# A change to a kernel

A Trainium2 kernel in Tile. Each change is traced through the code before it is run; then its result is given, and at the end why.

## The inputs

From the reference program:

~~~python
D_MODEL = 1024
BATCH = 1
SEQ = 1024
DEPTH = 1
RWKV_HEADS = 8
RWKV_HD = 64
RWKV_W = RWKV_HEADS * RWKV_HD
DECAY_LORA = 64
ICLR_LORA = 64
VRES_LORA = 32
GATE_LORA = 128
LNX_EPS = 64e-5
SB_HEADS = 8
SB_HD = 64
SB_W = SB_HEADS * SB_HD
SB_BLOCK = 128
MEM_LEN = 256
MEM_HEADS = 4
MEM_HD = 128
MEM_W = MEM_HEADS * MEM_HD
N_BRANCH = 3
BRANCH_W = 512
D_FF = 2816
CONV_W = 3
NORM_EPS = 1e-6
RWKV_SPLITS = (RWKV_W, RWKV_W, RWKV_W, DECAY_LORA, ICLR_LORA, GATE_LORA)
RWKV_COLS = sum(RWKV_SPLITS)
IN_COLS = RWKV_COLS + 3 * SB_W + MEM_W + N_BRANCH * D_MODEL
kernel_name = "hybrid_rwkv7_stickbreak_memxattn_convffn"
~~~

The reference program's inputs, by name, type and shape:

~~~text
x: float32 [1, 1024, 1024]
mem: float32 [1, 256, 1024]
norm1_g: float32 [1, 1024]
w_in: float32 [1, 1024, 6912]
shift_mu: float32 [1, 1792]
decay_w0: float32 [1, 512]
decay_w2: float32 [1, 64, 512]
iclr_a0: float32 [1, 512]
iclr_a2: float32 [1, 64, 512]
gate_g2: float32 [1, 128, 512]
k_k: float32 [1, 512]
k_a: float32 [1, 512]
r_k: float32 [1, 8, 64]
lnx_g: float32 [1, 512]
lnx_b: float32 [1, 512]
vres_v0: float32 [0, 512]
vres_v1: float32 [0, 512, 32]
vres_v2: float32 [0, 32, 512]
sb_q_norm_g: float32 [1, 64]
sb_k_norm_g: float32 [1, 64]
mem_norm_g: float32 [1, 1024]
w_mem_kv: float32 [1, 1024, 1024]
mem_q_norm_g: float32 [1, 128]
mem_k_norm_g: float32 [1, 128]
w_branch: float32 [1, 3, 512, 1024]
w_out: float32 [1, 1024, 1024]
norm2_g: float32 [1, 1024]
w_up: float32 [1, 1024, 5632]
conv_w: float32 [1, 3, 5632]
conv_b: float32 [1, 5632]
w_down: float32 [1, 2816, 1024]
~~~

## The kernel

This version passes the check below. Parts that the changes do not touch are left out, as marked.

~~~python
import itertools
import math
from contextlib import ExitStack
import numpy as np
import concourse.bass as bass
import concourse.tile as tile
from concourse import mybir
from concourse._compat import with_exitstack
F32 = mybir.dt.float32
F32R = mybir.dt.float32r
BF16 = mybir.dt.bfloat16
AF = mybir.ActivationFunctionType
ALU = mybir.AluOpType
AX = mybir.AxisListType
T = 1024
D = 1024
C = 64
NC = T // C
NG = NC // 2
# ... lines 20 to 25 left out
PCOLS = {}
# ... lines 27 to 41 left out
class Trunk:
    def __init__(self, ctx, tc, I, out):
        self.ctx, self.tc, self.nc, self.I, self.out = ctx, tc, tc.nc, I, out
        self.uid = 0
        self.pin = False
    def nm(self, s):
        self.uid += 1
        return f"{s}_{self.uid}"
    def t4(self, tag="w4", dt=F32, n=1024):
        pool = self.pool_a if tag in ("A", "it") else self.pool_w
        return pool.tile([128, n], dt, name=self.nm(tag), tag=tag, bufs=self.bufs_w[tag])
    def ps(self, tag="g"):
        return self.pool_ps.tile([128, 512], F32, name=self.nm(tag), tag=tag, bufs=self.bufs_p[tag])
    def small(self, tag, shape, dt=F32, bufs=2):
        return self.pool_s.tile(shape, dt, name=self.nm(tag), tag=tag, bufs=bufs)
    def par(self, name, i=0, n=1):
        o, _ = PCOLS[name]
# ... lines 59 to 63 left out
    def split_raw(self, raw, hi, lo):
        self.nc.scalar.activation(hi, raw, AF.Copy)
# ... lines 66 to 72 left out
    def mm3(self, outs, w, x, first, last):
        for pi, (a, b) in enumerate(((0, 0), (0, 1), (1, 0))):
            for h, o in enumerate(outs):
                self.mmul(o, w[a], x[b][h], start=(first and pi == 0), stop=(last and pi == 2))
    def proj(self, src):
        w = self.split_w(src)
        out = [self.ps("mm"), self.ps("mm")]
# ... lines 80 to 89 left out
    def mmul(self, *a, **k):
        self.pinned(self.nc.tensor.matmul(*a, **k))
    def colsum(self, out, sq, ones, start=True, stop=True):
        for q in (0, 64):
            self.mmul(out[q : q + 64], sq[:, q : q + 64], ones, start=start, stop=stop)
    def setup(self):
# ... lines 96 to 101 left out
        self.pool_wt = E(tc.tile_pool(name="weights", bufs=2))
# ... lines 103 to 111 left out
        self.scr = self.pool_d.tile([4, NG, 128, 1024], F32, name="scr")
        self.mad = self.pool_d.tile([128, 64, 64], F32, name="mad")
        self.vd = self.pool_d.tile([2, 2, NG, 64, 4, 64], F32, name="vd")
        self.td = self.pool_d.tile([2, NG, 2, 64, 2, 128], F32, name="td")
# ... lines 116 to 123 left out
    def consts(self):
# ... lines 125 to 131 left out
        nc.vector.tensor_scalar(self.omm, self.par("mu", 0, 14), -1.0, 1.0, ALU.mult, ALU.add)
        self.omka = self.pool_c.tile([128, 4], F32, name="omka")
        nc.vector.tensor_scalar(self.omka, self.par("k_a", 0, 4), -1.0, 1.0, ALU.mult, ALU.add)
    def rsqrt(self, out, ss, n, scale, eps):
        nc = self.nc
        t = self.small("rs", [128, 16])
        nc.vector.tensor_scalar(t[:, :n], ss, scale, eps, ALU.mult, ALU.add)
        nc.gpsimd.tensor_tensor(out, t[:, :n], self.half[:, :n], ALU.pow)
    def startup(self):
# ... lines 141 to 143 left out
        for k in range(8):
            if k < 6 and k % 2 == 0:
                raww = self.load_w(self.I["w_in"][first[k // 2]])
            raw = self.t4("at")
# ... lines 148 to 150 left out
            nc.scalar.activation(hi, raw, AF.Copy, scale=self.par("g1", k))
            nc.vector.scalar_tensor_tensor(lo, raw, self.par("g1", k), hi.bitcast(F32), ALU.mult, ALU.subtract)
            self.xhi.append(hi)
            self.xlo.append(lo)
            if k < 6 and k % 2 == 0:
# ... lines 156 to 160 left out
                ws.append(self.split_raw(raww, hi, lo))
            sq = self.t4("qk")
            nc.scalar.activation(sq, raw, AF.Square)
            if k:
                nc.vector.tensor_tensor(sq, sq, sqs[-1], ALU.add)
            sqs.append(sq)
        nc.sync.dma_start(self.kon, self.I["kon"])
        self.lora = self.t4("A")
        nc.sync.dma_start(self.lora, self.I["lora"])
        self.seg = self.t4("A")
        nc.sync.dma_start(self.seg, self.I["seg"])
        self.xin = lambda k: [[t[k][:, h * 512 : (h + 1) * 512] for h in range(2)] for t in (self.xhi, self.xlo)]
        pps = [[self.ps(t), self.ps(t)] for t in ("mm", "mm", "g")]
        for k in range(8):
            ks = slice(k * 128, (k + 1) * 128)
            for w, pp in zip(ws, pps):
# ... lines 177 to 181 left out
        self.wa = self.shifted(12, "A", pps[0])
        nc.scalar.activation(self.wa[0:64], self.wa[0:64], AF.Tanh)
        self.sg = self.shifted(13, "A", pps[1])
        nc.scalar.activation(self.sg, self.sg, AF.Sigmoid)
        return self.shifted(4, "at", pps[2])
    def row_norm(self, sq):
        nc = self.nc
        pst = self.ps("g")
# ... lines 190 to 199 left out
        self.rex = self.t4("at")
        for j in range(8):
            nc.scalar.activation(self.rex[:, j * 128 : (j + 1) * 128], self.ones, AF.Copy, scale=self.rsc[:, j : j + 1])
    def row_spread(self):
        for h, pt in enumerate(self.bcast_heads(self.rex)):
            self.nc.scalar.activation(self.rbc[:, h * 512 : (h + 1) * 512], pt, AF.Copy)
    def shifted(self, ti, tag, pp=None):
# ... lines 207 to 212 left out
        nc.scalar.activation(tmp[:, 1:1024], pr[:, 0:1023], AF.Copy, scale=self.par("mu", ti))
        out = self.t4(tag)
        nc.vector.scalar_tensor_tensor(out, pr, self.omm[:, ti : ti + 1], tmp, ALU.mult, ALU.add)
# ... lines 216 to 224 left out
    def bcast_heads(self, ex):
        out = []
        for h in range(2):
            pt = self.ps("g")
            for j in range(4):
                self.transpose(pt[:, j * 128 : (j + 1) * 128], ex[:, (h * 4 + j) * 128 : (h * 4 + j + 1) * 128])
            out.append(pt)
        return out
    def head_ss(self, sq):
        nc = self.nc
        pst = self.ps("g")
# ... lines 236 to 245 left out
    def shift_item(self, ti, out, name):
        w = self.split_w(self.I["w_in"][ti])
        yield
        pp = [self.ps("mm"), self.ps("mm")]
# ... lines 250 to 256 left out
        out.append(self.shifted(ti, "at", pp))
        self.fresh.append(name)
# ... lines 259 to 262 left out
    def rwkv_prep(self, p, krv, need):
# ... lines 264 to 267 left out
        if p == 0:
            for _ in range(6):
# ... lines 270 to 273 left out
        for hs in halves:
            pa, pu = self.ps("g"), self.ps("g")
            self.mmul(pa, lora[64:128, cs], wa[64:128, hs], start=True, stop=True)
            self.mmul(pu, lora[0:64, cs], wa[0:64, hs], start=True, stop=True)
# ... lines 278 to 284 left out
        for _ in range(2):
            yield
        cc = Q = su
        nc.vector.tensor_tensor_scan(cc, self.seg, su, 0.0, ALU.mult, ALU.add)
        for _ in range(2):
            yield
        pst = self.head_ss(P)
        mx = self.small("rs", [128, 16])
# ... lines 293 to 296 left out
        for hs in halves:
            pgh = self.ps("g")
            self.mmul(pgh, lora[:, 512 + p * 128 : 512 + (p + 1) * 128], self.sg[:, hs], start=True, stop=True)
            nc.scalar.activation(g[:, hs], pgh, AF.Copy)
        nc.scalar.activation(P, cc, AF.Exp, scale=-EXPM, bias=self.offs[:, 0:1])
        pc = self.pc[p]
        nc.scalar.activation(pc, cc.rearrange("p (c s) -> p c s", c=NC)[:, :, 63], AF.Exp, scale=-EXPM)
        nc.scalar.activation(Q, cc, AF.Exp, scale=EXPM, bias=self.offs[:, 1:2])
        ex = self.expand_heads(inv, "it")
        for _ in range(3):
# ... lines 307 to 312 left out
        for h, hs in enumerate(halves):
            pt = self.ps("g")
            for j in range(4):
                self.transpose(pt[:, j * 128 : (j + 1) * 128], v[:, (h * 4 + j) * 128 : (h * 4 + j + 1) * 128])
            nc.scalar.activation(vt[:, hs], pt, AF.Copy)
        for c2 in range(2):
            for h2 in range(2):
                nc.scalar.dma_start(
                    self.vd[p // 2, h2, :, :, p % 2 * 2 + c2].rearrange("g s i -> s g i"),
                    vt[c2 * 64 : c2 * 64 + 64].rearrange("s (g h i) -> s g h i", g=NG, h=2)[:, :, h2])
        for _ in range(2):
            yield
        kk, b = k, a
        for hs, bc in zip(halves, self.bcast_heads(ex)):
            nc.vector.scalar_tensor_tensor(kk[:, hs], k[:, hs], self.par("k_k", p), bc, ALU.mult, ALU.mult)
        nc.vector.tensor_tensor(b, kk, a, ALU.mult)
        def chain(h):
            hs = halves[h]
            bk, ra = self.t4("qk"), self.t4("qk")
            bk4, ra4 = (x.rearrange("p (c u s) -> p c u s", c=8, u=2) for x in (bk, ra))
# ... lines 333 to 339 left out
            self.spill(p, h, 0, ra, nc.sync)
            return bk, ra
        def gram(h, f, bk, ra):
            mt = self.t4("at")
            mt4 = mt.rearrange("p (c h t) -> p c h t", c=4, h=2)
            pm = [self.ps("g"), self.ps("g")]
            for c in range(4):
                o = (f * 4 + c) * 128
                for h2 in range(2):
                    q = slice(h2 * 64, h2 * 64 + 64)
                    self.mmul(pm[h2][:, c * 128 : (c + 1) * 128], bk[q, o : o + 128], ra[q, o : o + 128], start=True, stop=True)
            for h2 in range(2):
                nc.vector.tensor_tensor(
                    mt4[:, :, h2], pm[h2].rearrange("p (c t) -> p c t", c=4),
                    self.mm_mask.unsqueeze(1).to_broadcast([128, 4, 128]), ALU.mult)
            g0 = h * 4 + f * 2
            nc.sync.dma_start(
                self.scr[p, g0 : g0 + 2, :, 512:1024].rearrange("g q c -> q g c"), mt.rearrange("q (g c) -> q g c", g=2))
            for h2 in range(2):
                i0 = p * 32 + h2 * 16 + h * 8 + f * 4
                nc.sync.dma_start(self.mad[i0 : i0 + 4].rearrange("c s t -> s c t"), mt4[64 - h2 * 64 : 128 - h2 * 64, :, h2, 64:128])
        def decayed(h, bk):
            bp = self.t4("it")
            nc.gpsimd.tensor_tensor(
                self.c8(bp), self.c8(bk), pc[:, h * 8 : h * 8 + 8].unsqueeze(2).to_broadcast([128, 8, 128]), ALU.mult)
            return bp
        def turned(h, bp):
            bt = self.t4("at")
            for f in range(2):
                pt = self.ps("g")
                for c in range(4):
                    self.transpose(pt[:, c * 128 : (c + 1) * 128], bp[:, (f * 4 + c) * 128 : (f * 4 + c + 1) * 128])
                nc.scalar.activation(bt[:, f * 512 : (f + 1) * 512], pt, AF.Copy)
            self.spill(p, h, 256, bt, nc.scalar)
        u0 = chain(0)
        bp = decayed(0, u0[0])
        for _ in range(2):
            yield
        bon = v
        for hs in halves:
            pb = self.ps("g")
            self.mmul(pb, self.blk, rk[:, hs], start=True, stop=True)
            nc.vector.tensor_tensor(bon[:, hs], pb, v[:, hs], ALU.mult)
        nc.vector.scalar_tensor_tensor(bon, bon, self.par("lnx_b", p), g, ALU.add, ALU.mult)
        nc.sync.dma_start(self.ggd[p, 1], bon)
        nc.scalar.activation(g, g, AF.Copy, scale=self.par("lnx_g", p))
        nc.scalar.dma_start(self.ggd[p, 0], g)
        for _ in range(4):
            yield
        gram(0, 0, *u0)
        yield
        gram(0, 1, *u0)
        u1 = chain(1)
        for _ in range(2):
            yield
        turned(0, bp)
        bp = decayed(1, u1[0])
        for _ in range(4):
            yield
        gram(1, 0, *u1)
        yield
        gram(1, 1, *u1)
        for _ in range(3):
            yield
        turned(1, bp)
        nc.gpsimd.dma_start(self.inst[p * 32 : p * 32 + 32], self.mad[p * 32 : p * 32 + 32])
        yield
    def inverse(self):
        nc = self.nc
        X = self.inst
        for s in range(1, 63):
            n = 63 - s
            tmp = self.t4("it")
            tv = tmp[:, : s * n].rearrange("p (j t) -> p j t", j=s)
            self.pinned(nc.vector.tensor_tensor(tv, X[:, 0:s, s : s + 1].to_broadcast([128, s, n]), X[:, s : s + 1, s + 1 : 64].to_broadcast([128, s, n]), ALU.mult))
            yield
            self.pinned(nc.vector.tensor_tensor(X[:, 0:s, s + 1 : 64], X[:, 0:s, s + 1 : 64], tv, ALU.add))
            yield
        nc.vector.memset(X.rearrange("p s t -> p (s t)")[:, 0 : 64 * 64 : 65], 1.0)
        for p in range(4):
            for h2 in range(2):
                for cc in range(2):
                    i0 = p * 32 + h2 * 16 + cc
                    nc.gpsimd.dma_start(self.td[p // 2, :, h2, :, p % 2, cc * 64 : cc * 64 + 64], X[i0 : i0 + 15 : 2])
                    for _ in range(3):
                        yield
# ... lines 426 to 443 stand in the diff
                for h2 in range(2):
                    nc.sync.dma_start(V2[hq[h2], h2 * 256 : h2 * 256 + 256], self.vd[p // 2, h2, g].rearrange("s c i -> s (c i)"))
                nc.sync.dma_start(V2[:, 512:768], self.td[p // 2, g].rearrange("h s p i -> (h s) (p i)"))
                for i in range(2):
                    VTs[g, p + i] = [V2[:, h2 * 256 + i * 128 : h2 * 256 + i * 128 + 128] for h2 in range(2)], V2[:, 512 + i * 128 : 640 + i * 128]
        for p in range(4):
            load(0, p, "L")
        yield
        for p in range(0, 4, 2):
# ... lines 453 to 509 stand in the diff
    def norm_quarter(self, i):
        nc = self.nc
        nm, vs = self.small("hn", [128, 16]), self.small("hn", [128, 16])
        ys = [y[:, i * 256 : (i + 1) * 256] for y in self.y]
        for p, y in enumerate(ys):
            nc.vector.tensor_reduce(nm[:, p * 4 : p * 4 + 4], y.rearrange("p (g i) -> p g i", i=64), AX.X, ALU.add)
        nc.vector.tensor_scalar(nm, nm, -1.0 / 64, None, ALU.mult)
        yield
        groups = [[(y[:, j * 64 : (j + 1) * 64], p * 4 + j) for j in range(4)] for p, y in enumerate(ys)]
        for gs in groups:
            for y, j in gs:
                junk = self.small("jk", [128, 64], bufs=1)
                nc.scalar.activation(junk, y, AF.Square, bias=nm[:, j : j + 1], accum_out=vs[:, j : j + 1])
            yield
        rs = self.small("hf", [128, 16], bufs=4)
        self.rsqrt(rs, vs, 16, 1.0 / 64, 64e-5)
        yield
        for gs in groups:
            for y, j in gs:
                nc.vector.tensor_scalar(y, y, nm[:, j : j + 1], rs[:, j : j + 1], ALU.add, ALU.mult)
            yield
    def group_norm(self):
        nc = self.nc
        self.yT, gs = [], []
        for p in range(3):
            gs.append(self.load_gg(p))
        yield
        for p in range(4):
            y = self.y[p]
            gg, bg = gs[p]
            for h in range(2):
                hs = slice(h * 512, (h + 1) * 512)
                pt = self.ps("g")
                for j in range(4):
                    self.transpose(pt[:, j * 128 : (j + 1) * 128], y[:, (h * 4 + j) * 128 : (h * 4 + j + 1) * 128])
                nc.vector.tensor_tensor(gg[:, hs], pt, gg[:, hs], ALU.mult)
            nc.vector.tensor_tensor(y, gg, bg, ALU.add)
            self.yT.append(y)
            if p == 0:
                gs.append(self.load_gg(3))
            yield
    def load_gg(self, p):
        gg, bg = self.t4("at"), self.t4("at")
        self.nc.sync.dma_start(gg, self.ggd[p, 0])
        self.nc.sync.dma_start(bg, self.ggd[p, 1])
        return gg, bg
    def sb_v(self):
        nc = self.nc
        out = {}
        self.raw = []
        def item(jg, kt):
            hi, lo = self.split_w(self.I["w_v"][kt])
            yield
            if kt == 0:
                out[jg] = [self.ps("mm") for _ in range(4)]
            def mm(kk, j):
                k = kt * 2 + kk
                w = slice(kk * 512, (kk + 1) * 512)
                js = slice((jg * 4 + j) * 128, (jg * 4 + j + 1) * 128)
                for pi, (a, b) in enumerate(((self.xhi, hi), (self.xlo, hi), (self.xhi, lo))):
                    self.mmul(out[jg][j], a[k][:, js], b[:, w], start=(k == 0 and pi == 0), stop=(k == 7 and pi == 2))
            for i in range(4):
                for e in range(2):
                    if kt == 3:
                        mm(e, i)
                    else:
                        mm(i // 2, i % 2 * 2 + e)
                if kt == 3:
                    jj = jg * 4 + i
                    if i % 2 == 0:
                        raw = self.t4("at" if jg else "w4")
                    nc.scalar.activation(raw[:, (jj % 2) * 512 : (jj % 2 + 1) * 512], out[jg][i], AF.Copy, scale=self.rsc[:, jj : jj + 1])
                    if i % 2:
                        b = jj // 2 * 256 + 1
                        nc.scalar.dma_start(self.vsd[b : b + 256].rearrange("(e s) c -> s e c", e=2), raw.rearrange("s (e c) -> s e c", e=2))
                        self.raw.append(raw)
                if i == 1:
                    self.settle()
                yield
        return [item(jg, kt) for jg in range(2) for kt in range(4)]
    def differ(self):
        nc = self.nc
        vl8 = self.t4("ys", n=512)
        self.smask = self.t4("at")
        nc.gpsimd.memset(self.smask[:, :896], 0.0)
        nc.sync.dma_start(self.smask[:, 896:], self.I["sb"])
        for i, raw in enumerate(self.raw):
            v = self.t4("A")
            nc.sync.dma_start(v.rearrange("s (e c) -> s e c", e=2), self.vsd[i * 256 : i * 256 + 256].rearrange("(e s) c -> s e c", e=2))
            nc.vector.tensor_tensor(v, v, raw, ALU.subtract)
            self.v.append(v)
        nc.sync.dma_start(vl8[0:8], self.vsd[128 : T + 1 : 128])
        self.vlast = vl8
    def spread_last(self):
        nc, vl8 = self.nc, self.vlast
        self.vlast = self.small("jk", [128, 80], bufs=1)[:, :32]
        pt = self.ps("g")
        for u in range(8):
            for e in range(2):
                self.mmul(pt[e * 64 : e * 64 + 64, u * 4 : u * 4 + 4], vl8[0:8, u * 64 : u * 64 + 64], self.ident[0:8, e:8:2], start=True, stop=True)
# ... lines 610 to 624 left out
    def proj_item(self, src, fin, hook={}):
        w = self.split_w(src)
        yield
        out = [self.ps("mm"), self.ps("mm")]
# ... lines 629 to 642 left out
    def stream(self, items):
        gens = [i for i in items if not callable(i)]
        started = [0]
        def start(n):
            while started[0] <= min(n, len(gens) - 1):
                next(gens[started[0]])
                started[0] += 1
        n = 0
        for it in items:
            if callable(it):
                it()
                yield
            else:
                start(n + 1)
                n += 1
                yield from it
    def gate_item(self, b, d, hook={}, keep=None):
        nc = self.nc
        def fin(pp):
            g = self.t4()
            for h in range(2):
                nc.scalar.activation(g[:, h * 512 : (h + 1) * 512], pp[h], AF.Copy)
# ... lines 665 to 671 left out
            self.open_gates.append(close)
        return self.proj_item(self.I["w_in"][30 + b * 8 + d], fin, hook)
    def sb_qk(self, p, out):
# ... lines 675 to 677 left out
        def k_fin(pp):
            kr, sq = self.t4(), self.t4()
            for h in range(2):
                nc.scalar.activation(kr[:, h * 512 : (h + 1) * 512], pp[h], AF.Copy)
# ... lines 682 to 692 left out
        def k_split(i):
            kr = st["k"][1]
            K, KL = st["K"]
            for x in (K, KL):
                x.append(self.t4("qk", F32R))
            q, o = (lo64, hi64) if i == 0 else (hi64, lo64)
            nc.scalar.activation(K[i][q], kr[q], AF.Copy)
            nc.scalar.activation(K[i][o], kr[q], AF.Copy)
            nc.vector.tensor_tensor(KL[i][q], kr[q], K[i][q].bitcast(F32), ALU.subtract)
            nc.vector.tensor_tensor(KL[i][o], kr[q], K[i][q].bitcast(F32), ALU.subtract)
        def q_fin(pp):
            qr, sq = self.t4(), self.t4()
            for h in range(2):
                nc.scalar.activation(qr[:, h * 512 : (h + 1) * 512], pp[h], AF.Copy)
            nc.scalar.activation(sq, qr, AF.Square)
            st["q"] = sq, qr
        def q_split(i):
            qr = st["q"][1]
            st.setdefault("S", []).append(self.t4("qk", F32R))
            S = st["S"][i]
            q, o = (lo64, hi64) if i == 0 else (hi64, lo64)
            g = self.par("sbq")[q]
            nc.scalar.activation(S[q], qr[q], AF.Copy, scale=g)
            nc.vector.scalar_tensor_tensor(S[o], qr[q], g, S[q].bitcast(F32), ALU.mult, ALU.subtract)
            if i == 1:
                out.extend((st["S"], *st["K"], st["f"]))
# ... lines 719 to 725 left out
    def sb_attn(self, qk, need):
# ... lines 727 to 729 left out
        def front(u):
            p, half, h2, b = units[u]
            need(f"sb{p}")
            S, K, KL, nf = qk[p]
            W = (b + 1) * 128
            ts = slice(b * 128, (b + 1) * 128)
            sn = self.t4("at", n=1024)
            for w0 in range(0, W, 512):
                w1 = min(w0 + 512, W)
                pz = self.ps("g")
                self.mmul(pz[:, : w1 - w0], S[h2][:, ts], K[h2][:, w0:w1], start=True, stop=False)
                self.mmul(pz[:, : w1 - w0], S[h2][:, ts], KL[h2][:, w0:w1], start=False, stop=True)
# ... lines 742 to 744 left out
        def weigh(u):
            W = (units[u][3] + 1) * 128
            sn = st[u]
            self.pinned(nc.vector.tensor_tensor_scan(sn[:, :W][:, ::-1], sn[:, :W][:, ::-1], self.smask[:, 1024 - W :][:, ::-1], 1.0, ALU.mult, ALU.max))
        def mid(u):
            b = units[u][3]
            W = (b + 1) * 128
            at, sn = self.t4("at"), st[u]
            st[u] = at
            for w0 in range(0, W, 512):
                w1 = min(w0 + 512, W)
                pt = self.ps("g")
                for o in range(w0, w1, 128):
                    self.transpose(pt[:, o - w0 : o - w0 + 128], sn[:, o : o + 128])
                nc.scalar.activation(at[:, w0:w1], pt[:, : w1 - w0], AF.Copy)
        def back(u):
            p, half, h2, b = units[u]
            ats = [st.pop(u + i) for i in range(2)]
            if b % 4 == 0:
                st["py"] = self.ps("mm")
            py = st["py"]
            ts = slice(b % 4 * 64, b % 4 * 64 + 128)
            for j in range(b + 2):
                vo = (j % 2) * 512 + p * 128 + h2 * 64
                for i, at in enumerate(ats):
                    if j <= b + i:
                        self.mmul(
                            py[i * 64 : i * 64 + 64, ts], self.v[j // 2][:, vo : vo + 64], at[:, j * 128 : (j + 1) * 128],
                            start=(j == 0), stop=(j == b + i))
            if b % 4 == 2:
                q = slice(h2 * 64, h2 * 64 + 64)
                y = self.t4("ys", n=512)
# ... lines 777 to 800 left out
    def mem_kv(self):
        nc = self.nc
        mhi, mlo, sqs, st = [], [], [], {}
        def prep():
# ... lines 805 to 809 left out
            for kk in range(4):
                ks = slice(kk * 256, (kk + 1) * 256)
                g = self.par("memg", i * 4 + kk)
                nc.scalar.activation(hi[:, ks], raw[:, ks], AF.Copy, scale=g)
                nc.vector.scalar_tensor_tensor(lo[:, ks], raw[:, ks], g, hi[:, ks].bitcast(F32), ALU.mult, ALU.subtract)
            mhi.append(hi)
            mlo.append(lo)
            sqs.append(sq)
        def ss():
            pst = self.ps("g")
# ... lines 820 to 831 left out
        def mv(kt):
            whi, wlo = self.split_w(self.I["w_mv"][kt])
            yield
            if kt == 0:
                st["pv"] = [self.ps("mm"), self.ps("mm")]
            pv = st["pv"]
            for kk in range(2):
                k = kt * 2 + kk
                ws = slice(kk * 512, (kk + 1) * 512)
                for j in range(2):
                    js = slice(j * 128, (j + 1) * 128)
                    for pi, (a, w) in enumerate(((mhi, whi), (mlo, whi), (mhi, wlo))):
                        self.mmul(pv[j], mx(a, k, js), w[:, ws], start=(k == 0 and pi == 0), stop=(k == 7 and pi == 2))
                if kk == 0:
                    yield
            if kt == 3:
                vm = self.t4()
                for j in range(2):
                    nc.scalar.activation(vm[:, j * 512 : (j + 1) * 512], pv[j], AF.Copy, scale=st["r"][0][:, j : j + 1])
                nc.scalar.dma_start(self.vmd, vm)
            yield
        def mk(h):
# ... lines 854 to 859 left out
            pk = self.ps("mm")[:, :256]
# ... lines 861 to 866 left out
            nc.scalar.activation(kr[:, hs], pk, AF.Copy, scale=self.par("memk"))
# ... lines 868 to 870 left out
    def mem_kss(self):
        nc = self.nc
        sq, kr, rm, rm2 = self.mk
        pst = self.ps("g")
# ... lines 875 to 888 left out
    def mem_kbc(self):
        nc = self.nc
        kr, ex = self.mk
        for i in range(2):
            hs = slice(i * 512, (i + 1) * 512)
            pt = self.ps("g")
# ... lines 895 to 897 left out
        self.vm = self.t4("A")
        nc.sync.dma_start(self.vm, self.vmd)
        self.kx = [self.t4("A", F32R), self.t4("A", F32R)]
        nc.scalar.activation(self.kx[0], kr, AF.Copy)
        nc.vector.tensor_tensor(self.kx[1], kr, self.kx[0].bitcast(F32), ALU.subtract)
    def mem_q(self, h, out, hook):
        nc = self.nc
        st = []
        def fin(pp):
            sq = self.t4()
            qhi, qlo = self.t4("qk", F32R), self.t4("qk", F32R)
            for i in range(2):
                hs = slice(i * 512, (i + 1) * 512)
                nc.scalar.activation(qhi[:, hs], pp[i], AF.Copy, scale=self.par("memq"))
# ... lines 912 to 914 left out
        def ss():
            sq, qhi, qlo = st
            pst = self.ps("g")
# ... lines 918 to 921 left out
    def mem_attn(self, mq, need):
# ... lines 923 to 925 left out
        def front(v):
# ... lines 927 to 929 left out
            e = self.t4("at")
            sm = self.small("sm", [128, 4])
            for b2 in range(2):
                pz = self.ps("g")
# ... lines 934 to 952 left out
        def mid(v):
            e, pT = es[v], self.t4("at")
            for j in range(2):
                pt = self.ps("g")
                for b in range(4):
                    self.transpose(pt[:, b * 128 : (b + 1) * 128], e[:, b * 256 + j * 128 : b * 256 + (j + 1) * 128])
                nc.scalar.activation(pT[:, j * 512 : (j + 1) * 512], pt, AF.Copy)
            es[v] = pT
        def back(v):
# ... lines 962 to 964 left out
            py = self.ps("mm")
            for j in range(2):
                self.mmul(py, self.vm[:, j * 512 + h * 128 : j * 512 + (h + 1) * 128], pT[:, j * 512 : (j + 1) * 512], start=(j == 0), stop=(j == 1))
            nc.scalar.activation(y, py, AF.Copy)
# ... lines 969 to 978 left out
    def split_y(self, ys, last=False):
        nc = self.nc
        if last:
            his = [self.t4("at", F32R) for _ in ys]
# ... lines 983 to 986 left out
        for hi, y in zip(his, ys):
            lo = self.t4("A", F32R)
            nc.scalar.activation(hi, y, AF.Copy)
            nc.vector.tensor_tensor(lo, y, hi.bitcast(F32), ALU.subtract)
            out.append((hi, lo))
        return out
    def load_y(self, b):
        ys = []
        for k in range(4):
            y = self.t4("w4")
            self.nc.sync.dma_start(y, self.yd[b, k])
            ys.append(y)
        return self.split_y(ys)
# ... lines 1000 to 1002 left out
    def branch_item(self, b, d, st, first):
# ... lines 1004 to 1013 left out
        pp = [self.ps("mm"), self.ps("mm")]
# ... lines 1015 to 1024 left out
        if not first:
            nc.gpsimd.tensor_tensor(g, g, o, ALU.add)
        nc.gpsimd.dma_start(self.mrd[d], g)
        yield
    def branch(self, b, first):
        st = {}
        def load():
            st["y"] = self.load_y(b)
        items = []
        for d in range(8):
            if (b, d) not in self.stored:
                items.append(self.gate_item(b, d, keep=st))
            items.append(self.branch_item(b, d, st, first))
        return load, items
    def load_wo(self, k):
        slots = ["qk"] * 8 + ["at"] * 6 + ["it", "sp"]
        hl = [self.pool_l.tile([128, 1024], F32R, name="wo_sp", tag="sp", bufs=1) if s == "sp" else self.t4(s, F32R) for s in slots[2 * k : 2 * k + 2]]
        self.wo.append(self.split_raw(self.load_w(self.I["w_out"][k]), *hl))
    def branch_last(self):
# ... lines 1044 to 1047 left out
        self.mg0 = [[mg(f"mg0_{i}_{k}", [128, 2, 512]) for k in range(4)] for i in range(2)]
        self.mg1 = [[[mg(f"mg1_{i}_{t}_{k}", [128, 4, 256]) for k in range(2)] for t in range(2)] for i in range(2)]
        for d in range(8):
            if d % 2 == 0:
                w = self.split_w(self.I["w_br"][0, d // 2])
            g, o = self.t4("at"), self.t4()
            nc.sync.dma_start(g, self.gsd[0, d])
            nc.sync.dma_start(o, self.mrd[d])
            pp = [self.ps("mm"), self.ps("mm")]
            if d == 0:
                for i, (a, b) in enumerate(((0, 0), (1, 0), (0, 1))):
                    for k in range(4):
                        for h in range(2):
                            self.mmul(pp[h], w[a][:, k * 256 : k * 256 + 128], y[k][b][:, h * 512 : (h + 1) * 512],
# ... lines 1062 to 1067 left out
            for h in range(2):
                hs = slice(h * 512, (h + 1) * 512)
                nc.vector.tensor_tensor(g[:, hs], pp[h], g[:, hs], ALU.mult)
                nc.vector.tensor_tensor(g[:, hs], g[:, hs], o[:, hs], ALU.add)
# ... lines 1072 to 1075 left out
                for hi, lo, ts in parts:
                    nc.scalar.activation(hi, g[:, ts], AF.Copy)
                    nc.vector.tensor_tensor(lo, g[:, ts], hi.bitcast(F32), ALU.subtract)
    def out_proj(self):
# ... lines 1080 to 1084 left out
        raw1 = [self.t4("A").rearrange("p (k t) -> p k t", k=2) for _ in range(4)]
        def mm(tts, hooks={}):
            pp = [[self.ps("mm"), self.ps("mm")] for _ in tts]
            for k in range(8):
                for tt, o in zip(tts, pp):
# ... lines 1090 to 1098 left out
        def norm(tt, pp):
# ... lines 1100 to 1103 left out
            for n in range(2):
                ns = slice(n * 512, (n + 1) * 512)
                nc.vector.tensor_tensor(x[:, ns], pp[n], x[:, ns], ALU.add)
                nc.scalar.activation(sq[:, ns], x[:, ns], AF.Square, accum_out=ss[:, n : n + 1])
            nc.scalar.dma_start(self.x2d[tt], x)
            rs = self.small("rs2", [128, 1])
            nc.vector.tensor_tensor(rs, ss[:, 0:1], ss[:, 1:2], ALU.add)
            self.rsqrt(rs, rs, 1, 1.0 / D, 1e-6)
            nc.scalar.activation(sq, x, AF.Copy, scale=rs)
            return sq
        def spread(tt, sq):
            tl = slice((tt % 4) * 128, (tt % 4 + 1) * 128)
            for kb in range(2):
                pt = self.ps("g")
# ... lines 1118 to 1120 left out
                for kk in range(4):
# ... lines 1122 to 1124 left out
                    if kk < 2:
                        nc.scalar.activation(dst, src, AF.Copy, scale=self.par("g2", k))
# ... lines 1127 to 1140 left out
        def split(name, src, eng, ts=slice(0, 512)):
            for j in range(2):
                hi, lo = self.B[name][0][j][:, :, ts], self.B[name][1][j][:, :, ts]
                nc.scalar.activation(hi, src[j][:, :, ts], AF.Copy)
                self.pinned(eng.tensor_tensor(lo, src[j][:, :, ts], hi.bitcast(F32), ALU.subtract))
        def operand(name, pool, tag, **kw):
            self.B[name] = [[pool.tile([128, 2, 512], F32R, name=f"B{name}_{i}_{j}", tag=tag, **kw) for j in range(2)] for i in range(2)]
# ... lines 1148 to 1158 left out
        t2 = [self.pool_wt.tile([128, 2, 512], F32, name=self.nm("t2"), tag="wr", bufs=2) for _ in range(2)]
        self.early = []
        l4 = lambda name, dt: self.pool_l.tile([128, 1024], dt, name=self.nm(name), tag="l4")
        def weights(m, tag):
# ... lines 1163 to 1165 left out
            self.early.append(self.split_raw(w, hi, lo))
            return w
        def weight_sums(w1):
            w2, s = l4("wsec", F32), l4("wsum", F32)
            nc.sync.dma_start(w2, self.I["w_up"][1])
            nc.gpsimd.tensor_tensor(s[:, :512], w2[:, :512], w2[:, 512:], ALU.add)
            nc.gpsimd.tensor_tensor(s[:, 512:], s[:, :512], w1[:, :512], ALU.subtract)
            self.early.append(self.split_raw(s, l4("wsh", F32R), l4("wsl", F32R)))
# ... lines 1174 to 1177 left out
        w1 = weights(0, "at")
        for tt in range(2):
            sqs[tt] = norm(tt, first[tt])
        for tt in range(2, 8):
# ... lines 1182 to 1186 left out
            sqs[tt] = norm(tt, pp)
# ... lines 1188 to 1190 left out
    def up_phase(self, raws, t2, operand, split, late):
# ... lines 1192 to 1202 left out
        W, st = {}, {}
        def load(n):
            if n < len(pairs):
                tag, m = ("rw", pairs[n][0]) if n % 2 == 0 else ("wr", pairs[n][0])
                pool = self.pool_r if n % 2 == 0 else self.pool_wt
                W[n] = [pool.tile([128, 1024], F32, name=self.nm(tag), tag=tag, bufs=2) for _ in range(2)]
                for i in range(2):
                    nc.sync.dma_start(W[n][i], self.I["w_up"][m + i])
        def hl(src, pool, tags, n=1024):
            hi, lo = (pool.tile([128, n], F32R, name=self.nm(t), tag=t, bufs=16 if t == "l4" else 2) for t in tags)
            nc.scalar.activation(hi, src, AF.Copy)
            nc.gpsimd.tensor_tensor(lo, src, hi.bitcast(F32), ALU.subtract)
            return hi, lo
        L, R = slice(0, 512), slice(512, 1024)
        def prep1(n):
            w = self.early[4 * n] if n < 2 else hl(W[n][0], self.pool_wt, ("wh", "wl"))
            st[n, 1], st[n, 2] = [[x[:, c] for x in w] for c in (L, R)]
        def prep2(n):
            if n == 0:
                w = self.early[1]
            else:
                w1, w2 = W[n]
                s = self.t4("it")
                st[n, "s"] = s
                nc.gpsimd.tensor_tensor(s[:, L], w2[:, L], w2[:, R], ALU.add)
                nc.gpsimd.tensor_tensor(s[:, R], s[:, L], w1[:, L], ALU.subtract)
                w = hl(s, self.pool_l, ("l4", "l4"))
            st[n, 5], st[n, 6] = [[x[:, c] for x in w] for c in (L, R)]
        def prep3(n):
            if n == 0:
                w2, s4 = self.early[2], self.early[3][:, R]
            else:
                w1, w2 = W.pop(n)
                s = st.pop((n, "s"))
                s4 = self.pool_r.tile([128, 552], F32, name=self.nm("s4"), tag="s4", bufs=1)[:, :512]
                nc.gpsimd.tensor_tensor(w2[:, L], w1[:, L], w2[:, L], ALU.subtract)
                nc.gpsimd.tensor_tensor(s4, w1[:, R], s[:, R], ALU.subtract)
            w = hl(w2, self.pool_wt, ("wh", "wl"))
            st[n, 7], st[n, 4] = [[x[:, c] for x in w] for c in (L, R)]
            if n:
                st[n, 3] = hl(s4, self.pool_l, ("l4", "l4"), 512)
        def product(n, i, bank, first, last):
            w, b = st.pop((n, i)), self.B[side[i]]
            for k in range(4):
                ks = slice(k * 128, (k + 1) * 128)
                for pi, (u, v) in enumerate(((0, 0), (0, 1), (1, 0))):
                    self.mmul(
                        bank, w[u][:, ks], b[v][k // 2][:, k % 2], start=(first and k == 0 and pi == 0),
                        stop=(k == 3 and pi == 2), skip_group_check=not first)
        def bank():
            return self.ps("mm")
        def u_tile(scalar=False):
            u = self.r4("u", n=1026)
            if scalar:
                nc.scalar.activation(u[:, 0:2], self.ones[:, 0:2], AF.Copy, scale=0.0)
# ... lines 1258 to 1261 left out
        def conv_half(n, i, u, sg, h):
            m = pairs[n][0] + i
            c = self.ps("g")
            nc.scalar.activation(c, u[:, 2 + h * 512 : 514 + h * 512], AF.Identity, scale=self.par("cw2", m), bias=self.par("cb", m))
            nc.vector.scalar_tensor_tensor(c, u[:, 1 + h * 512 : 513 + h * 512], self.par("cw1", m), c, ALU.mult, ALU.add)
            nc.vector.scalar_tensor_tensor(c, u[:, h * 512 : 512 + h * 512], self.par("cw0", m), c, ALU.mult, ALU.add)
# ... lines 1268 to 1277 left out
        def act_sums(f, late):
            a11, a21, a12, a22 = (g_all[:, j] for j in range(4))
            tt = lambda o, x, y, op: self.pinned(nc.vector.tensor_tensor(o, x, y, op))
            if not late:
                tt(sa[:, 0], a21, a22, ALU.add)
# ... lines 1283 to 1290 left out
        def step(n, i):
            if i == 1:
                A = st[n, "A"] = bank()
                product(n, 1, A, True, True)
                p1 = st[n, "p1"] = self.r4("p1", n=512)
                nc.scalar.activation(p1, A, AF.Copy)
            elif i == 2:
                A = st.pop((n, "A"))
                product(n, 2, A, False, True)
                u = st[n, "u1"] = u_tile(n < 2)
                nc.scalar.activation(u[:, L2], A, AF.Copy)
            elif i == 5:
                C = st[n, "C"] = bank()
                product(n, 5, C, True, True)
            elif i == 6:
                Bk = st[n, "B"] = bank()
# ... lines 1307 to 1309 left out
                self.pinned(nc.vector.tensor_tensor(st[n, "u1"][:, R2], Bk, st[n, "p1"], ALU.add))
                if n and pairs[n - 1][2]:
                    act_sums(pairs[n - 1][1], True)
            elif i == 7:
# ... lines 1314 to 1316 left out
                nc.vector.tensor_tensor(v[:, L2], Bk, st.pop((n, "p1")), ALU.add)
                nc.vector.tensor_tensor(v[:, R2], st[n, "C"], v[:, L2], ALU.add)
            elif i == 40:
                Dk = st[n, "D"] = bank()
# ... lines 1321 to 1329 left out
            elif i == 3:
                C = st.pop((n, "C"))
                product(n, 3, C, False, True)
                u = st.pop((n, "u1"))
                nc.vector.tensor_tensor(u[:, R2], C, u[:, R2], ALU.add)
# ... lines 1335 to 1341 left out
        def u1_first(n):
            A = st.pop((n, "A"))
            product(n, 2, A, False, True)
            u = st[n, "u1"]
            nc.scalar.activation(u[:, L2], A, AF.Copy)
# ... lines 1347 to 1359 left out
        load(1)
# ... lines 1361 to 1366 left out
        operand("T4", self.pool_a, "A", bufs=4)
        split("T4", src["T4"], nc.vector)
        st[0, 3] = hl(self.early[3][:, R], self.pool_l, ("l4", "l4"), 512)
        for i in (6, 5, 7, 4, 3):
# ... lines 1371 to 1373 left out
            if i == 4:
                load(2)
        prep3(1)
        for n in range(1, len(pairs)):
# ... lines 1378 to 1380 left out
            for i in order:
# ... lines 1382 to 1387 left out
                if i == 5:
                    load(nxt + 1)
# ... lines 1390 to 1395 left out
    def down_phase(self):
# ... lines 1397 to 1403 left out
        us = [self.pool_wt.tile([128, 2, 512], F32, name=self.nm("u23"), tag="wl", bufs=2) for _ in range(2)]
        U = [us[tt // 2][:, tt % 2] for tt in range(4)]
# ... lines 1406 to 1414 left out
        def prep(s):
# ... lines 1416 to 1430 left out
            A = self.pool_r.tile([128, 2, 512], F32R, name=self.nm("da"), tag="T3", bufs=4)
            Wt = self.pool_r.tile([128, 2, 512], F32R, name=self.nm("dw"), tag="T2", bufs=4)
            self.pinned(nc.scalar.activation(A[:, 0], a, AF.Copy))
            self.pinned(nc.scalar.activation(Wt[:, 0], w, AF.Copy))
            self.pinned(nc.vector.tensor_tensor(A[:, 1], a, A[:, 0].bitcast(F32), ALU.subtract))
            nc.gpsimd.tensor_tensor(Wt[:, 1], w, Wt[:, 0].bitcast(F32), ALU.subtract)
            ready[s] = A, Wt
        def residual(half, n, tt):
            return self.x2d[half * 4 + tt, :, n * 512 : (n + 1) * 512]
        def xtiles(half, n):
            t = [self.t4("it").rearrange("p (k t) -> p k t", k=2),
# ... lines 1442 to 1449 left out
        puts, sums = [], []
        add = lambda o, a, b, op=ALU.add: self.pinned(nc.vector.tensor_tensor(o, a, b, op))
        def complete():
            for half, n, x, terms in sums:
                for tt in range(4):
                    for y in terms:
                        add(x[tt], x[tt], y[tt])
                    puts.append((half, n, tt, x[tt]))
# ... lines 1458 to 1462 left out
        def drain(i, banks):
            if i in (5, 7, 4):
                h, n = {5: (0, 1), 7: (1, 1), 4: (1, 0)}[i]
                qs = [[q[:, tt] for tt in range(4)]] if i == 7 else []
                sums.append((h, n, xtiles(h, n), qs + [U]))
            for tt, p in enumerate(banks):
                if i == 1:
                    self.pinned(nc.scalar.activation(p1[:, tt], p, AF.Copy))
                elif i == 3:
                    self.pinned(nc.scalar.activation(q[:, tt], p, AF.Copy))
                elif i == 6:
                    add(U[tt], p, p1[:, tt])
                elif i == 5:
                    add(q[:, tt], p, q[:, tt], ALU.subtract)
                    add(U[tt], p, U[tt])
                elif i == 7:
                    add(U[tt], p, p1[:, tt])
                elif i == 4:
                    add(U[tt], U[tt], p, ALU.subtract)
                elif i == 2:
                    add(p1[:, tt], p, p1[:, tt])
                    puts.append((0, 0, tt, p1[:, tt]))
        def last_residual():
            for tt in range(4):
                nc.sync.dma_start(q[:, tt], residual(0, 0, tt))
                self.pinned(nc.vector.tensor_tensor(p1[:, tt], p1[:, tt], q[:, tt], ALU.add))
# ... lines 1489 to 1494 left out
        for s, (i, f) in enumerate(steps):
            tag = "mm" if i in (1, 6, 7, 2) else "g"
            if f == 0 and i not in (5, 7):
                banks[tag] = [self.ps(tag) for _ in range(4)]
            A, Wt = ready.pop(s)
            for tt in range(4):
                tl = slice(tt * 128, (tt + 1) * 128)
                for pi, (u, v) in enumerate(((0, 0), (0, 1), (1, 0))):
                    self.mmul(banks[tag][tt], A[:, u, tl], Wt[:, v], start=(f == 0 and pi == 0 and i not in (5, 7)),
# ... lines 1504 to 1517 left out
    def weave(self, main, filler, ratio, off=300):
        acc = 0.0
        it = iter(main)
        while True:
            with self.tc.high_priority(offset=off):
                if next(it, self) is self:
                    return
            acc += ratio
            while acc >= 1.0:
                acc -= 1.0
                next(filler, None)
    def run(self):
# ... lines 1530 to 1533 left out
        self.pool_a = sr.enter_context(tc.tile_pool(name="ap", bufs=1, side="right"))
        self.bufs_w = {"w4": 3, "A": 4, "qk": 8, "at": 7, "ys": 1, "it": 1}
        self.pc = [self.pool_a.tile([128, NC], F32, name=f"pc{p}") for p in range(4)]
        self.inst = self.pool_a.tile([128, 64, 64], F32, name="inst", tag="inst")
        self.stored, self.open_gates = set(), []
        drain = lambda g: [None for _ in g]
        chain = itertools.chain
        self.pool_w = sw.enter_context(tc.tile_pool(name="w1", bufs=1, side="right"))
        krv, qk, mq = ([[] for _ in range(4)] for _ in range(3))
        krv[0].append(self.startup())
# ... lines 1544 to 1549 left out
        zero = self.t4("ys", n=512)
# ... lines 1551 to 1557 left out
        mark = lambda name: lambda: marks.add(name)
# ... lines 1559 to 1573 left out
        def pumped():
            due = 0
            for _ in self.stream(items):
                due += pace[0]
                while due >= 10:
                    due -= 10
                    next(inv, None)
                yield
        pump = pumped()
        def need(name):
            while name not in marks:
                next(pump)
# ... lines 1586 to 1594 left out
        next(st2)
# ... lines 1596 to 1604 left out
        sums = self.out_proj()
        sw.close()
        self.bufs_r = {"u": 3, "p1": 2}
        self.pool_r = sr.enter_context(tc.tile_pool(name="ff", bufs=2, side="right", reuse_waits="tile"))
# ... lines 1609 to 1636 left out
    tiles = lambda w, n: w.reshape(8, 128, n, 128).transpose(2, 1, 0, 3).reshape(n, 128, 1024)
# ... lines 1638 to 1658 left out
    I = {k: nc.dram_tensor(f"in_{k}_dram", a.shape, mybir.dt.from_np(a.dtype), kind="ExternalInput").ap() for k, a in arrays.items()}
# ... lines 1660 to 1670 left out
~~~

## The check

Each version is built for the chip and then run in the instruction-level simulator with its race detector on. The run must end, and the outputs must be finite and agree with the reference within bounds. A version can fail by a data race, a semaphore race, a deadlock, NaN or inf, wrong values, a read of memory that it has not written, or a refusal by the build. The simulator fills memory that was never written with NaN and refuses most reads of bytes that still belong to an earlier tile. Tile gives a tile its slot at its first write; tiles of one tag take their slots in the order in which the code first writes them, while other ready work may be reordered; a deadlock over slots is found when the kernel is built. The race detector takes semaphore waits and drains, with what follows from them, as order. Queue order serves between TensorE's matmuls and transposes, except in the row-tile case below; on another engine it does not order a compute instruction's write after an earlier compute instruction's read, whatever the distance. It also counts as data races, when nothing orders them, two engines on one PSUM bank and 32-partition quadrant, reads included; two matmuls from different row tiles of one tiling mode into one bank and quadrant; and two Pool instructions in which different Q7 cores both read or both write the same 16 partitions, the cores being counted from each operand's start partition. A wait on an engine's compute instruction covers its earlier compute instructions. Most reads of SBUF or PSUM bytes last written under another tensor's name are refused, padding included.

## Change 1, to the kernel above

~~~diff
--- before.py
+++ after.py
@@ -426,18 +426,16 @@
     def stage2(self):
         nc = self.nc
         self.y = [self.t4("qk") for _ in range(4)]
-        vs = self.t4("ys", n=512)
-        ut = self.t4("it", n=1080)[:, 0:512].rearrange("p (u c) -> p u c", u=8)
-        U = [[ut[:, 2 * p + i] for i in range(2)] for p in range(4)]
-        nc.gpsimd.memset(ut, 0.0)
+        uv = self.t4("ys", n=512).rearrange("p (u c) -> p u c", u=8)
+        U, v1 = [uv[:, p] for p in range(4)], [uv[:, 4 + p] for p in range(4)]
+        nc.gpsimd.memset(uv[:, 0:4], 0.0)
         hq = [slice(0, 64), slice(64, 128)]
         heads = [(p, h2) for p in range(4) for h2 in range(2)]
-        A, Y, W, S = (slice(o, o + 64) for o in range(0, 256, 64))
         Ls, VTs = {}, {}
         norm = iter(())
         def load(g, p, what="LV"):
             if "L" in what:
-                Ls[g, p] = self.t4("at")
+                Ls[g, p] = self.t4("it" if (g * 4 + p) % 8 == 7 else "at")
                 nc.sync.dma_start(Ls[g, p], self.scr[p, g])
             if "V" in what and p % 2 == 0:
                 V2 = self.t4("qk")
@@ -453,57 +451,59 @@
             load(0, p, "V")
         for _ in range(2):
             yield
-        for c in range(NC):
+        pb = [self.ps("g") for _ in range(4)]
+        def bank(c, j):
+            o = c % 2 * 256 + j * 64
+            return [b[:, o : o + 64] for b in pb]
+        def operands(c, p):
             g, cc = c // 2, c % 2
-            if cc and g + 1 < NG:
-                for p in range(3):
-                    load(g + 1, p)
-            us = []
-            for p in range(4):
-                L, (V, TT) = Ls[g, p], VTs[g, p]
-                us.append((
-                    U[p][cc], U[p][1 - cc], L[:, cc * 128 : (cc + 1) * 128], L[:, 256 + cc * 128 : 256 + (cc + 1) * 128],
-                    L[:, 512 + cc * 256 : 512 + (cc + 1) * 256], [v[:, cc * 64 : (cc + 1) * 64] for v in V],
-                    TT[:, cc * 64 : (cc + 1) * 64], vs[:, p * 64 : (p + 1) * 64], self.ps("g")))
-            def state(o, rs):
-                for p, h2 in heads if c else ():
-                    Uo, _, ra, _, _, _, _, _, pb = us[p]
-                    q = hq[h2]
-                    self.mmul(pb[q, o], ra[q, rs], Uo[q], start=True, stop=False)
-            state(A, Y)
-            for p, h2 in heads:
-                _, _, _, _, M, wv, _, v1, pb = us[p]
-                self.mmul(pb[hq[h2], A], M[hq[h2], h2 * 128 + 64 : h2 * 128 + 128], wv[h2][hq[h2]], start=(c == 0), stop=True)
-                if h2 == 1:
-                    nc.vector.tensor_copy(v1, pb[:, A])
-            yield
-            next(norm, None)
-            for p, h2 in heads:
-                _, _, _, _, _, wv, tt, v1, pb = us[p]
-                self.mmul(pb[hq[1 - h2], W], tt[hq[h2]], v1[hq[h2]], start=True, stop=True)
-                if h2 == 1:
-                    for q, w in zip(hq, wv[::-1]):
-                        nc.scalar.activation(w[q], pb[q, W], AF.Copy)
-            yield
-            next(norm, None)
-            state(Y, A)
-            for p, (Uo, Un, ra, bt, M, wv, tt, v1, pb) in enumerate(us):
+            L, (V, TT) = Ls[g, p], VTs[g, p]
+            return (L[:, cc * 128 : (cc + 1) * 128], L[:, 256 + cc * 128 : 256 + (cc + 1) * 128], L[:, 512 + cc * 256 : 512 + (cc + 1) * 256],
+                    [v[:, cc * 64 : (cc + 1) * 64] for v in V], TT[:, cc * 64 : (cc + 1) * 64])
+        def finish(c):
+            us = [operands(c, p) for p in range(4)]
+            Y, S = bank(c, 1), bank(c, 3)
+            for p, (_, bt, _, wv, _) in enumerate(us) if c < NC - 1 else ():
                 for h2, q in enumerate(hq):
-                    self.mmul(pb[q, Y], M[:, h2 * 128 : h2 * 128 + 64], wv[h2], start=(c == 0), stop=True)
-                if c < NC - 1:
-                    for h2, q in enumerate(hq):
-                        self.mmul(pb[q, S], bt[:, q], wv[h2], start=True, stop=True)
-                    nc.vector.scalar_tensor_tensor(Un, Uo, self.pc[p][:, c : c + 1], pb[:, S], ALU.mult, ALU.add)
+                    self.mmul(S[p][q], bt[:, q], wv[h2], start=True, stop=True)
+                nc.vector.scalar_tensor_tensor(U[p], U[p], self.pc[p][:, c : c + 1], S[p], ALU.mult, ALU.add)
+            g, r = c // 2, slice(c % 2 * 64, c % 2 * 64 + 64)
+            for p, (_, _, M, wv, _) in enumerate(us):
                 for h2, q in enumerate(hq):
-                    nc.scalar.activation(self.y[p][cc * 64 : cc * 64 + 64, g * 128 + h2 * 64 : g * 128 + h2 * 64 + 64], pb[q, Y], AF.Copy)
-            if cc and g + 1 < NG:
-                load(g + 1, 3)
-            yield
-            next(norm, None)
-            if c % 4 == 3:
+                    self.mmul(Y[p][q], M[:, h2 * 128 : h2 * 128 + 64], wv[h2], start=(c == 0), stop=True)
+                    nc.scalar.activation(self.y[p][r, g * 128 + h2 * 64 : g * 128 + h2 * 64 + 64], Y[p][q], AF.Copy)
+        def begin(c):
+            us = [operands(c, p) for p in range(4)]
+            A, Y, W = (bank(c, j) for j in range(3))
+            for p, (ra, _, M, wv, _) in enumerate(us):
+                for q in hq if c else ():
+                    self.mmul(A[p][q], ra[q, 64:128], U[p][q], start=True, stop=False)
+                for h2, q in enumerate(hq):
+                    self.mmul(A[p][q], M[q, h2 * 128 + 64 : h2 * 128 + 128], wv[h2][q], start=(c == 0), stop=True)
+                nc.vector.tensor_copy(v1[p], A[p])
+            for p, h2 in heads if c else ():
+                q = hq[h2]
+                self.mmul(Y[p][q], us[p][0][q, 0:64], U[p][q], start=True, stop=False)
+            for p, (_, _, _, wv, tt) in enumerate(us):
+                for h2 in range(2):
+                    self.mmul(W[p][hq[1 - h2]], tt[hq[h2]], v1[p][hq[h2]], start=True, stop=True)
+                for q, w in zip(hq, wv[::-1]):
+                    nc.scalar.activation(w[q], W[p][q], AF.Copy)
+        for c in range(NC + 1):
+            if c:
+                finish(c - 1)
+            if c < NC:
+                begin(c)
+            if c % 4 == 0 and c:
                 for _ in norm:
                     pass
-                norm = self.norm_quarter(c // 4)
+                norm = self.norm_quarter(c // 4 - 1)
+            if c % 2 == 0 and c // 2 + 1 < NG:
+                for p in range(4):
+                    load(c // 2 + 1, p)
+            for _ in range(3 if c < NC else 1):
+                yield
+                next(norm, None)
         for _ in norm:
             next(norm, None)
             yield
~~~

### Trace

1. The diff, hunk by hunk.
- Hunk 1a: `vs` ("ys") and `ut` ("it") merge into `uv` ("ys", 8 blocks of 64 columns). `U[p]` is block p, single-buffered; `v1[p]` is block 4+p. The memset covers blocks 0 to 3.
- Hunk 1b: every eighth `L` tile, `(g * 4 + p) % 8 == 7`, moves from "at" (7 bufs) to "it" (1 buf).
- Hunk 2a: four "g" PSUM tiles `pb` are allocated once. `bank(c, j)` gives columns `c % 2 * 256 + j * 64`, with A, Y, W, S at j = 0 to 3, all in the one bank `pb[p]`.
- Hunk 2b: the loop body splits into `begin(c)` and `finish(c)`. The state matmul into Y moves into `begin`, ahead of the W matmuls; S moves ahead of the closing Y matmul.
- Hunk 2c: all four loads of group `c // 2 + 1` are traced at even c; `norm_quarter` starts at c = 4, 8, 12, 16.

2. First writes in `uv`. `U[p]` is zeroed by `nc.gpsimd.memset(uv[:, 0:4], 0.0)`, an SBUF operand, legal for GpSimd. Its first read is in `finish(0)`. `v1[p]` is written on all 128 partitions by `tensor_copy(v1[p], A[p])` before the W matmuls read it. The in-place update of `U[p]` in `finish(c)` is traced after the reads in `begin(c)` and before those in `begin(c + 1)`, so Tile's dependencies give the values that the double buffer gave. It has one PSUM tensor input, `S[p]`, which is the permitted number.

3. Slots for `L`. Before the loop, group 0 takes four "at" slots. At c = 0 group 1 loads p = 0, 1, 2 into "at" (7 of 7) and p = 3 (index 7) into "it". At c = 2 the order is `finish(1)`, `begin(2)`, loads of group 2 (indices 8 to 11, all "at"); `finish(1)` is the last reader of group 0, so four slots come free. At c = 4 `finish(3)` frees group 1, and group 3 takes three "at" slots and "it" (index 15). At c = 12 group 7 loads, index 31 into "it", after `finish(11)` frees index 23. Each wait is on instructions traced earlier, so no cycle forms within these lines.

4. Slots for `V2` in "qk" (8 bufs). `self.y` holds 4, and each group takes 2. Two groups are live at once: 4 + 2 + 2 = 8, exactly full, and group g+2 is traced after the last `finish` of group g.

5. PSUM slots. Four "g" tiles now stay live through all 16 chunks. `bufs_p["g"]` is left out; the printed `banks[tag] = [self.ps(tag) for _ in range(4)]` in `down_phase` holds four "g" tiles together, so there are at least 4. What `run` traces between the yields of `stage2` is also left out, so a "g" user blocked there cannot be shown from the printed lines.

6. Trip c = 0 in `pb[p]`. `begin(0)`: A (columns 0:64) gets one matmul per half with `start=True, stop=True`; the Y state matmul is skipped by `if c else ()`; W (128:192) is written with start. `finish(0)`: S (192:256) with start, then Y (64:128) with `start=(c == 0)`, true. Every group is a single matmul, and the values are right.

7. Trip c = 1, columns A 256:320, Y 320:384, W 384:448, S 448:512. For A, per p: two state matmuls with `start=True, stop=False`, on partitions 0:64 and 64:128, then two closing matmuls with start false. Does the second start clear the first? The Trainium skill, "PSUM — Partial Sum Buffer", states that a start clears the written-bits over the whole 2 KiB bank, but only in the quadrants that the matmul writes. The halves are quadrants 0-1 and 2-3, so each A group accumulates as intended.

8. The Y group at c = 1. TensorE sequence on `pb[p]`, partitions 0:64, in program order, which the same page gives as the order in which matmuls start and complete:
- `mmul(Y[p][q], us[p][0][q, 0:64], U[p][q], start=True, stop=False)`: data in 320:384, bits set there.
- `mmul(W[p][hq[1 - h2]], ..., start=True, stop=True)` with h2 = 1: same bank, same quadrants; the bits of 320:384 are cleared.
- `mmul(S[p][q], bt[:, q], wv[h2], start=True, stop=True)` in `finish(1)`: cleared again.
- `mmul(Y[p][q], M[:, ...], wv[h2], start=(c == 0), stop=True)`: start is false and the bit is clear, so it overwrites.

The partial `ra·U` is lost. Partitions 64:128 follow the same course with W at h2 = 0. The old code ran `state(Y, A)` after W and closed Y before S, so no start fell inside the group. `U` after `finish(0)` is `S`, non-zero, so chunks 1 to 15 lose the state term. Chunk 15 skips S but still has W in between. The result is finite and wrong, in 15 of 16 chunks, on every schedule.

9. Can the build stop it first? `product` passes `skip_group_check=not first`, so there is some check on groups. There it is switched off for a start-false matmul that follows a stopped group. What it does with a start into other columns of a bank with an open group is not in the printed lines, and the Trainium skill does not say; for the chip it reports wrong numbers without an error.

10. Row tiles in one bank. A at c = 1: the matmuls for partitions 0:64 read rows 0:64 and those for 64:128 read rows 64:128, so each quadrant sees one row tile. W crosses over: rows 64:128 write partitions 0:64, directly after the Y state matmul from rows 0:64 wrote those quadrants. Is that ordered? W reads `v1[p]`, so it waits on the VectorE copy, which waited on the A matmuls of p. The Y state matmuls are traced after those A matmuls, so that wait does not cover them. In the old code the row-tile-0 writers before W were only the A matmuls, which the copy covered. For every p from c = 1, Y(rows 0:64, quadrants 0-1) and W(rows 64:128, quadrants 0-1) have the same 64×64 tiling and the same bank.

11. Does another wait close step 10? Y[p] shares its bank with the VectorE read of A[p], so Y[p] waits on that copy, and W[p] waits on the same copy. No ScalarE or VectorE instruction touches `pb[p]` between the two, and the other p loops wait only on their own copies, whose A matmuls all precede every Y state matmul. Nothing but TensorE queue order separates Y[p] from W[p], and the check does not accept queue order across row tiles. This pair is first met in `begin(1)`.

12. Following trips. A at c+1 (rows 0:64 into quadrants 0-1) waits on the `U[p]` update, which waited on S, later than W, so that crossing is ordered. Cross-engine reads of one bank (`self.y` copies, the `U` update) lie inside one tile, which Tile serialises.

13. Ranking. Two faults are certain from the printed lines. The lost Y partial (step 8) shows in the final comparison at the latest. The unordered row-tile pair (steps 10 and 11) is a property of the semaphore structure and is met during the run, at chunk 1, before any output is compared. A slot deadlock on "g" would come earlier but rests on unseen lines. The expected first failure is the PSUM row-tile race, with wrong values behind it.

Verdict before the run: it fails with a data race (chance of passing: 3 in 100).

### Result

The version failed with a data race.

~~~text
PsumBankConflict: PSUM bank conflict (core 0): PE WRITE(g_1247_6981) and the earlier PE WRITE(g_1247_6981) both use PSUM bank 6, partitions 64-95, and nothing orders them: the earlier instruction is PE instruction #4126 and engine PE is only synchronized with PE instructions through #4124. PSUM collision: two Tensor Engine matmuls from different row tiles (stationary operands at SBUF partitions 64 and 0, tiling mode 64x64) write the same PSUM bank quadrant (partitions 64-127 and 64-127) without ordering. The PE array runs different row tiles of one tiling mode concurrently; on trn2 this is NRT error 1004 (PSUM_COLLISION) at 4 or more fp32 columns per matmul and silently wrong sums at 1-2 columns.
Prior Instruction I-7131 :  PE Matmult out=[dt.float32@g_1247_6981_set+33088:[[512, 64], [1, 64]]] in=[dt.float32@ys_1223_6782_set+32768:[[512, 64], [1, 64]], dt.float32@at_1224_6784_set+65664:[[1024, 64], [1, 64]]] start_tensor_calc=True stop_tensor_calc=False tile_size=(64, 64) tile_position=(64, 64) 
Current Instruction I-7138 :  PE Matmult out=[dt.float32@g_1247_6981_set+33152:[[512, 64], [1, 64]]] in=[dt.float32@ys_1223_6782_set+256:[[512, 64], [1, 64]], dt.float32@qk_1242_6940_set+576:[[1024, 64], [1, 64]]] start_tensor_calc=True stop_tensor_calc=True tile_size=(64, 64) tile_position=(0, 64) 
~~~

## Trying a fix

Steps 10 and 11 found it. PE #4126 (I-7131) is the Y state matmul, rows 64:128, column 320; I-7138 is W with h2 = 0, rows 0:64, column 384. PE's wait reaches only #4124. Moving Y into finish also cures step 8.

~~~diff
--- before.py
+++ after.py
@@ -464,16 +464,20 @@
             us = [operands(c, p) for p in range(4)]
             Y, S = bank(c, 1), bank(c, 3)
-            for p, (_, bt, _, wv, _) in enumerate(us) if c < NC - 1 else ():
-                for h2, q in enumerate(hq):
-                    self.mmul(S[p][q], bt[:, q], wv[h2], start=True, stop=True)
-                nc.vector.scalar_tensor_tensor(U[p], U[p], self.pc[p][:, c : c + 1], S[p], ALU.mult, ALU.add)
             g, r = c // 2, slice(c % 2 * 64, c % 2 * 64 + 64)
-            for p, (_, _, M, wv, _) in enumerate(us):
+            for p, (ra, bt, M, wv, _) in enumerate(us):
+                if c < NC - 1:
+                    for h2, q in enumerate(hq):
+                        self.mmul(S[p][q], bt[:, q], wv[h2], start=True, stop=True)
+                for q in hq if c else ():
+                    self.mmul(Y[p][q], ra[q, 0:64], U[p][q], start=True, stop=False)
                 for h2, q in enumerate(hq):
                     self.mmul(Y[p][q], M[:, h2 * 128 : h2 * 128 + 64], wv[h2], start=(c == 0), stop=True)
+                if c < NC - 1:
+                    nc.vector.scalar_tensor_tensor(U[p], U[p], self.pc[p][:, c : c + 1], S[p], ALU.mult, ALU.add)
+                for h2, q in enumerate(hq):
                     nc.scalar.activation(self.y[p][r, g * 128 + h2 * 64 : g * 128 + h2 * 64 + 64], Y[p][q], AF.Copy)
         def begin(c):
             us = [operands(c, p) for p in range(4)]
-            A, Y, W = (bank(c, j) for j in range(3))
+            A, W = bank(c, 0), bank(c, 2)
             for p, (ra, _, M, wv, _) in enumerate(us):
                 for q in hq if c else ():
@@ -482,7 +486,4 @@
                     self.mmul(A[p][q], M[q, h2 * 128 + 64 : h2 * 128 + 128], wv[h2][q], start=(c == 0), stop=True)
                 nc.vector.tensor_copy(v1[p], A[p])
-            for p, h2 in heads if c else ():
-                q = hq[h2]
-                self.mmul(Y[p][q], us[p][0][q, 0:64], U[p][q], start=True, stop=False)
             for p, (_, _, _, wv, tt) in enumerate(us):
                 for h2 in range(2):
~~~

The ScalarE copies of W now stand between W and the Y state matmuls in each bank, and within its chunk W follows only the A matmuls that the v1 copy covers. No start falls inside the Y group, and Y reads U before its update. Slot demand is unchanged: four PSUM tiles and the same SBUF tiles. The remaining risk is a fault later than chunk 1, which the first run never reached. Chance of passing: 84 in 100.

The patched version passed the check.

The run confirms the new order: the race report is gone and the outputs agree with the reference, though the patched version was not run on a chip. The patch cures both the row-tile pair and the lost Y partial. It gives up the Y state matmuls between A and W, and the update of `U[p]` ahead of the closing Y matmuls. S still comes before Y. The hunks were tested only together.

## Why change 1 failed

The rule stands in the message and in the Trainium skill, "PSUM — Partial Sum Buffer", which agree: matmuls from different row tiles of one tiling mode may write one bank and quadrant only with an order between them, and the TensorE queue alone does not give it.

The same W matmul also stands in the original kernel, where only A matmuls preceded it in its chunk's bank and `state(Y, A)` followed the W copies.

On a chip an overlap of these 64-column writes raises error 1004. Six matmuls, by id, lie between the two, and no run shows the overlap itself.

The trace in hindsight. Steps 10 and 11 decided it, and they hold. The trace spelled out the pair in quadrants 0-1; the message reports its mirror in partitions 64-127, which h2 = 0 issues first.

Step 5 rested on the left-out `bufs_p["g"]` and `run`, and step 9 left the group check open. The result settles the slots: the build accepted the four live "g" tiles. Step 8's overwritten partial never reached the comparison, because the race stopped the run first; the patched version does not have it.

To carry over. When matmuls that share one PSUM bank are reordered, list the writers per bank and quadrant with their row tiles, and find the wait or drain that orders each pair from different row tiles of one tiling mode. Check also that no `start=True` matmul lands in those quadrants while an accumulation group is open.
